# A change to a kernel

A Trainium2 kernel in raw Bass. Each change is traced through the code before it is run; then its result is given, and at the end why.

## The inputs

From the reference program:

~~~python
D_MODEL = 1024
BATCH = 1
SEQ = 256
DEPTH = 2
DEC_BATCH = 8
DEC_SEQ = 4
PAST_LEN = 256
PAGE_SIZE = 128
N_A_LAYERS = DEPTH // 2
N_B_LAYERS = DEPTH - N_A_LAYERS
GDN_DK = 128
GDN_DV = 128
GDN_HEADS = D_MODEL // GDN_DK
GDN_QK = GDN_HEADS * GDN_DK
GDN_VW = GDN_HEADS * GDN_DV
GDN_CONV_CH = 2 * GDN_QK + GDN_VW
GDN_IN = GDN_CONV_CH + GDN_VW + 2 * GDN_HEADS
CONV_W = 4
GDN_CHUNK = 64
DIFF_HEADS = 8
DIFF_DH = D_MODEL // (2 * DIFF_HEADS)
ROPE_THETA = 10000.0
Q_BLOCK = 128
N_GROUPS = 4
EXP_PER_GROUP = 8
N_EXPERTS = N_GROUPS * EXP_PER_GROUP
D_FF_EXPERT = 512
TOP_K = 2
MOE_BLOCK = 128
EPS = 1e-6
kernel_name = 'yoco_gdn_diffattn_hmoe_step'
F32 = jnp.float32
~~~

The reference program's inputs, by name, type and shape:

~~~text
x_prompt: float32 [1, 256, 1024]
x_sample: float32 [8, 4, 1024]
state_delta: float32 [1, 8, 8, 128, 128]
state_conv: float32 [1, 8, 3, 3072]
cache_k: float32 [20, 128, 8, 128]
cache_v: float32 [20, 128, 8, 128]
page_table: int32 [8, 2]
norm_a: float32 [1, 1024]
w_in_a: float32 [1, 1024, 4112]
conv_w_a: float32 [1, 4, 3072]
a_log: float32 [1, 8]
dt_bias: float32 [1, 8]
onorm_a: float32 [1, 128]
w_out_a: float32 [1, 1024, 1024]
kv_norm: float32 [1024]
w_kv: float32 [1024, 2048]
norm_b: float32 [1, 1024]
w_q_b: float32 [1, 1024, 1024]
lam_b: float32 [1, 4, 64]
subln_b: float32 [1, 128]
w_out_b: float32 [1, 1024, 1024]
norm_m: float32 [2, 1024]
w_rg: float32 [2, 1024, 4]
b_rg: float32 [2, 4]
w_re: float32 [2, 1024, 32]
b_re: float32 [2, 32]
w_gate_e: float32 [2, 32, 1024, 512]
w_up_e: float32 [2, 32, 1024, 512]
w_down_e: float32 [2, 32, 512, 1024]
final_norm: float32 [1024]
~~~

## The kernel

This version passes the check below. Parts that the changes do not touch are left out, as marked.

~~~python
import math
from contextlib import ExitStack
import numpy as np
import concourse.bass as bass
from concourse import mybir
F32 = mybir.dt.float32
U32 = mybir.dt.uint32
I32 = mybir.dt.int32
ACT = mybir.ActivationFunctionType
ALU = mybir.AluOpType
AX = mybir.AxisListType
D_MODEL = 1024
SEQ = 256
DEC_BATCH = 8
DEC_SEQ = 4
PAST_LEN = 256
PAGE_SIZE = 128
N_PAGES = PAST_LEN // PAGE_SIZE
# ... lines 19 to 24 left out
DH = 64
N_GROUPS = 4
EXP_PER_GROUP = 8
N_EXPERTS = 32
D_FF_EXPERT = 512
TOP_K = 2
EPS = 1e-6
LAYERS = 2
T_DEC = DEC_BATCH * DEC_SEQ
T_ALL = SEQ + T_DEC
TILE_ROWS = [128, 128, T_DEC]
TOK_TILES = len(TILE_ROWS)
KT = D_MODEL // 128
FT = D_FF_EXPERT // 128
SLOTS = 64
MAIN_GROUPS = N_EXPERTS // 2
OVER_LEVELS = -(-T_ALL // SLOTS) - 1
OVER_GROUPS = -(-((TOP_K * T_ALL) // SLOTS - 1) // 2)
FAR = 1e30
NOWHERE = 1024.0
SLOT_COUNT = 9
# ... lines 46 to 68 left out
ACC_COLS = CW_COLS - (CONV_W - 1)
# ... lines 70 to 89 left out
def gdn_phase(nc, m):
    ctx, sems = ExitStack(), []
    with ctx:
        def sb(name, shape, dt=F32):
            return ctx.enter_context(nc.sbuf_tensor(f"gdn_{name}", shape, dt))
        def sem(name):
            sems.append(nc.alloc_semaphore(f"gdn_{name}"))
            return sems[-1]
        NT, rows, H = TOK_TILES, TILE_ROWS, HEADS
        at = [slice(128 * t, 128 * t + rows[t]) for t in range(NT)]
        resid, ident, ones = m["resid"], m["ident"], m["ones"]
        norm_b, sq, xn = (m["ring"][1][:, 1, D_MODEL * j:D_MODEL * (j + 1)] for j in range(3))
        oT = m["ring"][0][:, 0, 0:H * T_ALL].rearrange("p (h t) -> p h t", h=H)
        osum = m["ring"][1][:, 1, 0:H * T_ALL].rearrange("p (h t) -> p h t", h=H)
        ss = sb("ss", [128, NT])
# ... lines 105 to 112 left out
        G = sb("G", [128, NT, H])
# ... lines 114 to 133 left out
        D = sb("D", [128, T_ALL])
# ... lines 135 to 156 left out
        w_out = m["ring"][2][:].rearrange("p a n -> p (a n)").rearrange("p (h n) -> p h n", h=H)
        B = [ctx.enter_context(nc.psum_tensor(f"gdn_bank{i}", [128, 512], F32)) for i in range(8)]
# ... lines 159 to 167 left out
        slot_in = [s["q_in"], s["k_in"], s["v_in"], s["z_in"]]
# ... lines 169 to 394 left out
        def _(dve):
            V = nc.vector
            st = {"base": 0, "n": 0}
            def link(ins):
                st["n"] += 1
                ins.then_inc(s["v"], 1)
                dve.wait_ge(s["v"], st["base"] + st["n"])
# ... lines 402 to 406 left out
            V.tensor_scalar(ss[:, :], ss[:, :], 1.0 / D_MODEL, EPS, ALU.mult, ALU.add).then_inc(s["mean_made"], 1)
# ... lines 408 to 414 left out
                V.scalar_tensor_tensor(xn[0:r, :], resid[0:r, t, :], ss[0:r, t:t + 1], norm_b[0:r, :], ALU.mult, ALU.mult).then_inc(s["normed"], 1)
                dve.wait_ge(s["xT_made"], 2 * t + 1)
                V.tensor_copy(xT[:, 0:4, at[t]], B[0][:, :].rearrange("p (k r) -> p k r", k=4)[:, :, 0:r]).then_inc(s["xT_kept"], 1)
# ... lines 418 to 487 left out
            def chain(h, prepare, projected):
                first = isinstance(h, int) and h == 0
# ... lines 490 to 591 left out
                    V.tensor_tensor(resid[0:r, t, 512 * j:512 * j + 512], resid[0:r, t, 512 * j:512 * j + 512], out[0:r, :], ALU.add).then_inc(s["out_kept"], 1)
            dve.wait_ge(s["out_kept"], 2 * NT)
        @block.tensor
        def _(pe):
            T = nc.tensor
            xv = xn[:, :].rearrange("p (c k) -> p k c", k=KT)
# ... lines 598 to 611 left out
            def project(h, j, lo=0, hi=KT):
                if lo == 0:
                    first = isinstance(h, int) and h == 0
# ... lines 615 to 643 left out
            def chain(h, prepare, projected):
                first = isinstance(h, int) and h == 0
# ... lines 646 to 788 left out
def attn_constants():
    c = {}
    half = DH // 2
# ... lines 792 to 804 left out
    col = np.arange(64)
# ... lines 806 to 809 left out
def attn_phase(nc, m):
    ctx, sems = ExitStack(), []
    with ctx:
        def sb(name, shape, dt=F32):
            return ctx.enter_context(nc.sbuf_tensor(f"at_{name}", shape, dt))
        def sem(name):
            sems.append(nc.alloc_semaphore(f"at_{name}"))
            return sems[-1]
        NT, rows, H = TOK_TILES, TILE_ROWS, HEADS
# ... lines 819 to 834 stand in the diff
        aTu = sb("aT", [128, 2, 3, 128])
        mxu = sb("mx", [128, 2, 4])
        smu = sb("sm", [128, 2, 4])
# ... lines 838 to 901 stand in the diff
                        page = sp.value_load(pages[0:1, bass.ds(4 * pair + 2 * b + i, 1)], min_val=0, max_val=N_PHYS - 1)
                        if later and b == 0 and i == 0:
                            if j == 0:
                                sp.wait_ge(s["KT_made"], 8 * pair)
                            else:
# ... lines 907 to 934 stand in the diff
                if later(pair):
                    pool.wait_ge(s["S_made"], pair)
                nc.gpsimd.tensor_copy(QBs[:, :, :, :], QB[:, bass.ds(2 * pair, 2), :, :]).then_inc(s["QBs_made"], 1)
# ... lines 938 to 940 left out
            def cut(i, u):
                h = 2 * i + u
                if later(i):
                    pool.wait_ge(s["qk_T"], h - 1)
                e = bass.ds(256 * i + 128 * u, 128)
                nc.gpsimd.tensor_copy(qk_h[:, u, 0, :, :], q_t[:, 0:2, e]).then_inc(s["sliced"], 1)
                nc.gpsimd.tensor_copy(qk_h[:, u, 1, :, :], k_t[:, 0:2, e]).then_inc(s["sliced"], 1)
# ... lines 948 to 954 left out
        def _(act):
            A = nc.scalar
            act.wait_ge(s["squares"], 1)
            for t in range(NT):
# ... lines 959 to 972 stand in the diff
                A.copy(XK[:, b, :, PAST_LEN:], B[5][:, 0:256].rearrange("p (h r) -> p h r", h=H)).then_inc(s["dT_kept"], 1)
            def samples(pair):
                for b in range(2):
                    for j in (1, 3):
                        act.wait_ge(s["KT_made"], 8 * pair + 4 * b + j + 1)
                        if later(pair) and b == 0 and j == 1:
                            act.wait_ge(s["S_made"], pair)
                        A.copy(XK[:, b, 2 * j:2 * j + 2, 0:PAST_LEN], B[4 + j][:, :].rearrange("p (h r) -> p h r", h=2)).then_inc(s["KT_kept"], 1)
                act.wait_ge(s["S_kept"], pair + 1)
                A.activation(P[:, 0:T_ALL], P[:, 0:T_ALL], ACT.Exp, bias=mx[:, 1:2], scale=DH ** -0.5, accum_out=sm[:, 0:1]).then_inc(s["S_exp"], 1)
# ... lines 983 to 986 left out
            A.activation(rot[:, 0:256], B[0][:, 0:256], ACT.Sqrt, scale=1.0 / DK, bias=m["eps"][:, 0:1]).then_inc(s["od_root"], 1)
            def turned(i, u):
                act.wait_ge(s["qk_T"], 2 * i + u + 1)
                A.copy(qkT[:, u, 0, :], B[4 + u][:, 0:256]).then_inc(s["qkT_kept"], 1)
                A.copy(qkT[:, u, 1, :], B[4 + u][:, 256:512]).then_inc(s["qkT_kept"], 1)
            def heads(i, more):
                for u in range(2):
                    act.wait_ge(s["sc_kept"], 2 * i + u + 1)
                    for t in range(2):
                        for c in range(2):
                            lo = SCORES * c + 128 * t
                            n = 128 * (t + 1)
                            A.activation(Pu[:, u, lo:lo + n], Pu[:, u, lo:lo + n], ACT.Exp, bias=mxu[:, u, 2 * t + c:2 * t + c + 1],
                                         scale=DH ** -0.5, accum_out=smu[:, u, 2 * t + c:2 * t + c + 1]).then_inc(s["sc_exp"], 1)
# ... lines 1001 to 1003 left out
                for u in range(2):
                    act.wait_ge(s["paT_made"], 2 * i + u + 1)
# ... lines 1006 to 1011 stand in the diff
            heads(0, True)
# ... lines 1013 to 1019 stand in the diff
                    act.wait_ge(s["onT_made"], 2 * t + j + 1)
                    A.activation(oT[:, 4 * j:4 * j + 4, at[t]], B[2 * t + j][:, :].rearrange("p (h r) -> p h r", h=4), ACT.Copy, scale=subln[:, 0:1]).then_inc(s["onT_kept"], 1)
        @block.vector
        def _(dve):
            V = nc.vector
            st = {"base": 0, "n": 0}
            def link(ins):
                st["n"] += 1
# ... lines 1028 to 1062 stand in the diff
                for a in range(2):
                    V.tensor_tensor(y[:, :, a, :], x[:, :, a, :], c, ALU.mult)
                    last = V.tensor_tensor(z[:, :, a, :], x[:, :, 1 - a, :], sn, ALU.mult)
                    if a:
                        link(last)
# ... lines 1068 to 1078 stand in the diff
                for h in range(H):
                    V.tensor_copy(QB[64 * c:64 * c + 64, :, h, 32 * c + 4 * h:32 * c + 4 * h + 4],
                                  qTd[64 * c:64 * c + 64, h, :].rearrange("p (b q) -> p b q", q=DEC_SEQ)).then_inc(s["QB_made"], 1)
            pre = st["n"]
            def samples(pair):
                for b in range(2):
                    for j in (0, 2):
                        dve.wait_ge(s["KT_made"], 8 * pair + 4 * b + j + 1)
                        if later(pair) and b == 0 and j == 0:
                            dve.wait_ge(s["S_made"], pair)
                        V.tensor_copy(XK[:, b, 2 * j:2 * j + 2, 0:PAST_LEN], B[4 + j][:, :].rearrange("p (h r) -> p h r", h=2)).then_inc(s["KT_kept"], 1)
# ... lines 1090 to 1095 left out
                V.tensor_scalar(mx[:, 1:2], mx[:, 0:1], -(DH ** -0.5), None, ALU.mult).then_inc(s["S_kept"], 1)
# ... lines 1097 to 1099 left out
                V.tensor_scalar(P[:, 0:T_ALL], P[:, 0:T_ALL], sm[:, 1:2], None, ALU.mult).then_inc(s["a_made"], 1)
# ... lines 1101 to 1124 left out
            def scores(i, u):
# ... lines 1126 to 1132 left out
                V.tensor_scalar(mxu[:, u, :], mxu[:, u, :], -(DH ** -0.5), None, ALU.mult).then_inc(s["sc_kept"], 1)
            def weights(i, u):
                dve.wait_ge(s["sc_exp"], 8 * i + 4 * u + 4)
                link(V.reciprocal(smu[:, u, :], smu[:, u, :]))
                for t in range(2):
                    last = V.tensor_scalar(smu[:, u, 2 * t + 1:2 * t + 2], smu[:, u, 2 * t + 1:2 * t + 2], lam[:, 2:3], None, ALU.mult)
                link(last)
                parts = [(Pu[:, u, 128 * t:128 * t + 128 * (t + 1)], Pu[:, u, SCORES + 128 * t:SCORES + 128 * t + 128 * (t + 1)]) for t in range(2)]
                for t in range(2):
                    last = V.tensor_scalar(parts[t][1], parts[t][1], smu[:, u, 2 * t + 1:2 * t + 2], None, ALU.mult)
                link(last)
                for t in range(2):
                    last = V.scalar_tensor_tensor(parts[t][0], parts[t][0], smu[:, u, 2 * t:2 * t + 1], parts[t][1], ALU.mult, ALU.add)
                last.then_inc(s["pa_made"], 1)
            def heads(i):
                for u in range(2):
                    scores(i, u)
                for u in range(2):
                    weights(i, u)
# ... lines 1152 to 1155 left out
                heads(i)
                assert st["n"] == P_STEPS, st["n"]
# ... lines 1158 to 1211 stand in the diff
            for j, src in ((4, q_t), (5, k_t)):
                for h in range(H):
                    last = T.transpose(B[j][:, 32 * h:32 * h + 32], src[0:T_DEC, 2, 128 * h:128 * h + 128], ident[0:T_DEC, 0:T_DEC])
            last.then_inc(s["dT_made"], 1)
            pe.wait_ge(s["dT_kept"], 3)
            def samples(pair):
# ... lines 1218 to 1243 left out
                for b in range(2):
                    for f in range(2):
                        for i in range(N_PAGES + 1):
                            for h in range(4 * f, 4 * f + 4):
                                values = Vc[:, b, i, 128 * h:128 * h + 128] if i < N_PAGES else v_t[0:T_DEC, 2, 128 * h:128 * h + 128]
                                weights = aT[:, i, 32 * b:32 * b + 32] if i < N_PAGES else aT[0:T_DEC, 2, 32 * b:32 * b + 32]
                                lane = 32 * (h % 4)
# ... lines 1251 to 1275 left out
            def heads(i, more, following):
                for u in range(2):
# ... lines 1278 to 1281 left out
                    for t in range(2):
                        for c in range(2):
                            lane = slice(64 * c, 64 * c + 64)
# ... lines 1285 to 1298 left out
                for u in range(2):
# ... lines 1300 to 1309 left out
                    T.matmul(out[:, 128:256], aTu[:, u, 2, :], v_t[:, 1, e], start=False, stop=True).then_inc(s["o_made"], 1)
# ... lines 1311 to 1316 left out
            for t in range(2):
                pe.wait_ge(s["on_made"], t + 1)
                for j in range(2):
                    for h in range(4):
                        last = T.transpose(B[2 * t + j][:, 128 * h:128 * h + 128], o_t[:, t, 128 * (4 * j + h):128 * (4 * j + h) + 128], ident[:, :])
# ... lines 1322 to 1334 stand in the diff
    ctx, sems = ExitStack(), []
    with ctx:
        def sb(name, shape, dt=F32):
            return ctx.enter_context(nc.sbuf_tensor(f"moe{layer}_{name}", shape, dt))
        def pb(name, shape, dt=F32):
            return ctx.enter_context(nc.psum_tensor(f"moe{layer}_{name}", shape, dt))
        def sem(name):
            sems.append(nc.alloc_semaphore(f"moe{layer}_{name}"))
            return sems[-1]
        NT, rows = TOK_TILES, TILE_ROWS
        at = [slice(128 * t, 128 * t + rows[t]) for t in range(NT)]
        resid, ident, ones = m["resid"], m["ident"], m["ones"]
        norm_b, w_router, norm_T, b_router = m["norm_row"], m["w_router"], m["norm_col"], m["b_router"]
        slots = m["slots"]
        sb("late_slots", [128, SLOT_COUNT - 6, SLOT_COLS])
        xn = sb("xn", [128, NT, D_MODEL])
        xrT = sb("xrT", [128, KT, T_ALL])
        ss = sb("ss", [128, NT])
        rstd = sb("rstd", [128, NT])
# ... lines 1354 to 1364 left out
        both = sb("both", [128, NT, N_EXPERTS])
        ktmp = sb("ktmp", [128, TOP_K, NT, N_EXPERTS])
        lane = sb("lane", [128, NT, N_EXPERTS])
# ... lines 1368 to 1371 left out
        table = sb("table", [128, 2, MAIN_GROUPS], U32)
        gate = sb("gate", [128, TOP_K, NT])
        gden = sb("gden", [128, NT])
        ratio = sb("ratio", [128, NT])
        gate_last = sb("gate_last", [128, TOP_K, NT])
        selT = sb("selT", [128, T_ALL])
        rank = sb("rank", [128, NT, N_EXPERTS])
        counts = sb("counts", [128, N_EXPERTS])
        nover = sb("nover", [128, N_EXPERTS])
        cend = sb("cend", [128, N_EXPERTS])
        cstart = sb("cstart", [128, N_EXPERTS])
# ... lines 1383 to 1385 left out
        oge = sb("oge", [128, TOP_K, NT, OVER_GROUPS + 1])
        olow = sb("olow", [128, TOP_K, NT])
        colhot_o = sb("colhot_o", [128, TOP_K, NT, OVER_GROUPS])
        entry_o = sb("entry_o", [128, TOP_K, NT, 2, OVER_GROUPS])
        place_o = sb("place_o", [128, TOP_K, NT, 128])
        table_o = sb("table_o", [128, 2, OVER_GROUPS], U32)
        obf = sb("obf", [1, 2 * OVER_GROUPS, N_EXPERTS])
        ovalf = sb("ovalf", [1, 2 * OVER_GROUPS + 2])
        ngf = sb("ngf", [1, 4])
        steer = sb("steer", [1, 2 * OVER_GROUPS + 2], I32)
        rows_in = sb("rows_in", [128, 1], U32)
        rows_out = sb("rows_out", [128, 1], U32)
        xr_flat = xrT[:].rearrange("p k r -> p (k r)")
        xn_flat = xn[:].rearrange("p t d -> p (t d)")
        xg = xr_flat[:, 0:1024]
        xgT = xr_flat[:, 1024:2048].rearrange("p (k r) -> p k r", k=KT)
        silu, hid = xn_flat[:, 0:512], xn_flat[:, 512:1024]
# ... lines 1403 to 1405 left out
        back = slots[:, 6:8, :].rearrange("p a n -> p (a n)")[:, 0:NT * TOP_K * D_MODEL].rearrange("p (t k d) -> p t k d", t=NT, k=TOP_K)
# ... lines 1407 to 1428 left out
        slot_in = m["slot_in"][layer]
        xn_dram, y_dram = m["xn_dram"], m["y_dram"][layer]
        y_rows = y_dram.rearrange("(t k) d -> t k d", k=TOP_K)
        y_flat = y_dram.rearrange("(p a) (b d) -> p (a b) d", p=96, d=512)
        W = m["expert_views"][layer]
        LAST = MAIN_GROUPS - 1
        def fill(p):
            return 16 * (p // SLOT_COUNT + 1)
# ... lines 1437 to 1447 stand in the diff
                slot = p % SLOT_COUNT
                ahead = 0 if turns is None else turns * 3
# ... lines 1450 to 1452 left out
                else:
                    expert = bass.ds(turns * 6 + (2 * g + i % 2), 1)
                sp.dma_start(slots[:, slot:slot + 1, :], W[i // 2][:, expert, :]).then_inc(slot_in[slot], 16)
# ... lines 1456 to 1489 left out
        def _(pool):
            P = nc.gpsimd
# ... lines 1492 to 1595 left out
        def _(dve):
            V = nc.vector
            n = [0]
            def link(ins):
                n[0] += 1
                ins.then_inc(s["v"], 1)
                dve.wait_ge(s["v"], n[0])
# ... lines 1603 to 1607 left out
                    V.tensor_copy(xrT[:, 4 * j:4 * j + 4, at[t]], ps_xT[t][:, j, :, 0:rows[t]]).then_inc(s["xT_kept"], 1)
# ... lines 1609 to 1613 left out
                V.scalar_tensor_tensor(xn[0:r, t, :], resid[0:r, t, :], rstd[0:r, t:t + 1], norm_b[0:r, :], ALU.mult, ALU.mult).then_inc(s["normed"], 1)
# ... lines 1615 to 1744 left out
            for h in range(2):
                for t in range(NT):
# ... lines 1747 to 1749 left out
                    half = resid[0:r, t, 512 * h:512 * h + 512]
# ... lines 1751 to 1765 left out
        def _(pe):
            T = nc.tensor
            def transposes(t):
                xv = resid[0:rows[t], t, :].rearrange("p (c k) -> p k c", k=KT)
# ... lines 1770 to 1855 left out
            with pe.Fori(0, 4) as j:
                for c in range(3):
                    slot, filled = pieces(c + 1)
                    later = [j * 32 + f for f in filled]
# ... lines 1860 to 1886 left out
def final_phase(nc, m):
    ctx, sems = ExitStack(), []
    with ctx:
        def sem(name):
            sems.append(nc.alloc_semaphore(f"fin_{name}"))
            return sems[-1]
        NT, rows = TOK_TILES, TILE_ROWS
        norm_b = ctx.enter_context(nc.sbuf_tensor("fin_norm", [128, D_MODEL], F32))
        sq = ctx.enter_context(nc.sbuf_tensor("fin_sq", [128, D_MODEL], F32))
        ss = ctx.enter_context(nc.sbuf_tensor("fin_ss", [128, NT], F32))
        cleared, squares, mean_made, roots, inverse, norm_in, normed, stored = (sem(n) for n in (
# ... lines 1898 to 1900 left out
        def _(sp):
            sp.dma_start(norm_b[:], m["final_norm"].rearrange("(a d) -> a d", a=1).broadcast_to([128, D_MODEL])).then_inc(norm_in, 16)
            for t in range(NT):
                sp.wait_ge(normed, t + 1)
                dst = m["y_prompt"][0, 128 * t:128 * t + 128, :] if t < 2 else m["y_sample"].rearrange("b l d -> (b l) d")
# ... lines 1906 to 1917 left out
        def _(dve):
            nc.vector.memset(ss[:], 1.0).then_inc(cleared, 1)
            dve.wait_ge(squares, NT)
            nc.vector.tensor_scalar(ss[:, :], ss[:, :], 1.0 / D_MODEL, EPS, ALU.mult, ALU.add).then_inc(mean_made, 1)
            dve.wait_ge(roots, 1)
            nc.vector.reciprocal(ss[:, :], ss[:, :]).then_inc(inverse, 1)
            dve.wait_ge(inverse, 1)
            dve.wait_ge(norm_in, 16)
            for t in range(NT):
                r = rows[t]
                nc.vector.scalar_tensor_tensor(m["resid"][0:r, t, :], m["resid"][0:r, t, :], ss[0:r, t:t + 1], norm_b[0:r, :],
                                               ALU.mult, ALU.mult).then_inc(normed, 1)
    nc.clear_and_free_semaphores(sems)
    nc.all_engine_barrier(sem_only=True)
def decoder_step(nc, m, shapes):
    m["xn_dram"] = nc.dram_tensor("xn_rows", (T_ALL, D_MODEL), F32, kind="Internal").ap()
    m["y_dram"] = [nc.dram_tensor(f"expert_rows{i}", (TOP_K * T_ALL, D_MODEL), F32, kind="Internal").ap() for i in range(LAYERS)]
    with ExitStack() as ctx:
        def sb(name, shape):
            return ctx.enter_context(nc.sbuf_tensor(name, shape, F32))
        width = sum(shapes.values())
        consts_at = SBUF_START + 4 * TOK_TILES * D_MODEL
        slots_at = (consts_at + 4 * width + 31) // 32 * 32
        fenced = slots_at + 4 * 6 * SLOT_COLS
        sb("fence", [128, (fenced - nc.sbuf_base) // 4])
        inputs_cols = D_MODEL + KT * (N_GROUPS + N_EXPERTS) + KT + N_GROUPS + N_EXPERTS
        inputs_at = (nc.sbuf_usable_end - 4 * inputs_cols) // 32 * 32
# ... lines 1945 to 1950 stand in the diff
        m["w_router"] = inputs[:, D_MODEL:start].rearrange("p (k n) -> p k n", k=KT)
        m["norm_col"] = inputs[:, start:start + KT]
        m["b_router"] = inputs[:, start + KT:start + KT + N_GROUPS + N_EXPERTS]
# ... lines 1954 to 1964 left out
        m["slot_in"] = [[ctx.enter_context(nc.semaphore(f"slot{n}_in_{i}")) for n in range(SLOT_COUNT)] for i in range(LAYERS)]
        m["router_in"] = [ctx.enter_context(nc.semaphore(f"router_in_{i}")) for i in range(LAYERS)]
        def prefetch(eng, layer, pieces):
            for p in pieces:
                e = 2 * (p // 6) + p % 2
                eng.dma_start(m["slots"][:, p:p + 1, :], m["expert_views"][layer][p % 6 // 2][:, e:e + 1, :]).then_inc(m["slot_in"][layer][p], 16)
        def router_inputs(eng, layer):
            done = m["router_in"][layer]
            eng.dma_start(m["norm_row"], m["norm_m"][layer:layer + 1, :].broadcast_to([128, D_MODEL])).then_inc(done, 16)
            eng.dma_start(m["norm_col"], m["norm_m"][layer].rearrange("(p t) -> p t", t=KT)).then_inc(done, 16)
            eng.dma_start(m["w_router"][:, :, 0:N_GROUPS], m["w_rg"][layer].rearrange("(p t) n -> p t n", t=KT)).then_inc(done, 16)
# ... lines 1976 to 1981 stand in the diff
        moe_phase(nc, m, 0)
        attn_phase(nc, m)
        moe_phase(nc, m, 1)
        final_phase(nc, m)
_OUTS = [("y_prompt", (1, SEQ, D_MODEL)), ("y_sample", (DEC_BATCH, DEC_SEQ, D_MODEL)),
         ("sd_prompt", (1, 1, HEADS, DK, DK)), ("sc_prompt", (1, 1, CONV_W - 1, CONV_CH)),
         ("k_prompt", (1, SEQ, HEADS, 2 * DH)), ("v_prompt", (1, SEQ, HEADS, 2 * DH)),
         ("sd_sample", (1, DEC_BATCH, HEADS, DK, DK)), ("sc_sample", (1, DEC_BATCH, CONV_W - 1, CONV_CH)),
# ... lines 1990 to 2007 left out
~~~

## The check

Each version is built for the chip and then run in the instruction-level simulator with its race detector on. The run must end, and the outputs must be finite and agree with the reference within bounds. A version can fail by a data race, a semaphore race, a deadlock, NaN or inf, wrong values, a read of memory that it has not written, or a refusal by the build. The simulator fills memory that was never written with NaN and refuses most reads of bytes that still belong to an earlier tile.

## Change 1, to the kernel above

~~~diff
--- before.py
+++ after.py
@@ -819,16 +819,16 @@
         at = [slice(128 * t, 128 * t + rows[t]) for t in range(NT)]
         resid, ident, ones = m["resid"], m["ident"], m["ones"]
         ss = sb("ss", [128, NT])
-        gains = sb("gains", [128, 2, KT])
+        rstd = sb("rstd", [128, NT])
+        cosr = sb("cosr", [128, NT, DH // 2])
+        sinr = sb("sinr", [128, NT, DH // 2])
+        gains, subln, lam_in, pages = m["gains"], m["subln"], m["lam_in"], m["pages"]
         kvq = [sb(n, [128, NT, D_MODEL]) for n in ("k", "v", "q")]
         k_t, v_t, q_t = kvq
         rot = sb("rot", [128, 512])
         rot2 = sb("rot2", [128, 512])
-        lam_in = sb("lam_in", [128, 4, DH])
         lam = sb("lam", [128, 4])
         coef = sb("coef", [128, 1])
-        pages = sb("pages", [1, DEC_BATCH * N_PAGES], I32)
-        subln = sb("subln", [128, 1])
         qTd = sb("qTd", [128, H, T_DEC])
         QBs = sb("QBs", [128, 2, H, 64])
         Pu = sb("P", [128, 2, SCORES * 2])
@@ -838,64 +838,43 @@
         P, aT, mx, sm = Pu[:, 0], aTu[:, 0], mxu[:, 0], smu[:, 0]
         o_ss = sb("o_ss", [128, 2, H])
         qkT = sb("qkT", [128, 2, 2, 256])
+        o_junk = sb("o_junk", [128, 2, 128])
         oT = sb("oT", [128, H, T_ALL])
         XK = sb("XK", [128, 2, KT, T_ALL])
         qk_h = XK[:].rearrange("p x k r -> p (x k r)")[:, 0:1024].rearrange("p (u j t e) -> p u j t e", u=2, j=2, t=2)
         o_t = q_t
         flat = [m["ring"][n][:].rearrange("p a n -> p (a n)") for n in range(3)]
-        wslot = [flat[0][:, 0:4096], flat[0][:, 4096:], flat[1][:, 0:4096]]
-        wslot = [w.rearrange("p (k n) -> p k n", k=KT) for w in wslot]
-        xh = flat[2][:, 0:1024]
-        sq = flat[2][:, 1024:2048]
-        QB = flat[1][:, 4096:].rearrange("p (b h r) -> p b h r", b=DEC_BATCH, h=H)
-        Kc = flat[2][:, 0:4096].rearrange("p (b i n) -> p b i n", b=2, i=N_PAGES)
-        Vc = flat[2][:, 4096:].rearrange("p (b i n) -> p b i n", b=2, i=N_PAGES)
-        w_out = flat[0].rearrange("p (h n) -> p h n", h=H)
-        o_sq = P[:, 0:512]
+        wslot = [m["slots"][:, n, :].rearrange("p (k n) -> p k n", k=KT) for n in range(6)]
+        Kc = flat[0][:, 0:4096].rearrange("p (b i n) -> p b i n", b=2, i=N_PAGES)
+        Vc = flat[0][:, 4096:].rearrange("p (b i n) -> p b i n", b=2, i=N_PAGES)
+        QB = flat[1][:, 0:4096].rearrange("p (b h r) -> p b h r", b=DEC_BATCH, h=H)
+        w_out = flat[2].rearrange("p (h n) -> p h n", h=H)
+        sq = Pu[:].rearrange("p u n -> p (u n)")[:, 0:1024]
         BB = [ctx.enter_context(nc.psum_tensor(f"at_pair{i}", [128, 2, 512], F32)) for i in range(2)]
         B = [BB[0][:, 0, :], BB[0][:, 1, :], BB[1][:, 0, :], BB[1][:, 1, :]]
         B += [ctx.enter_context(nc.psum_tensor(f"at_bank{i}", [128, 512], F32)) for i in range(4, 8)]
         s = {n: sem(n) for n in (
-            "consts_in w0_in w1_in w2_in squares mean_made roots xh_made xT_made xT_kept lam_in lam_out kv_made kv_kept rotated q_rotated stored "
+            "w0_in w1_in w2_in w3_in w4_in w5_in squares roots inverse turns_made xT_made xT_kept lam_in lam_out kv_made kv_kept rotated q_rotated stored "
             "dT_made dT_kept QB_clear QB_made K0_in V0_in KT_made KT_kept QBs_made S_made S_kept S_exp a_made aT_made aT_kept od_made od_kept "
             "rows_kept od_T od_sq od_sum od_root od_done sliced qk_T qkT_kept sc_made sc_kept sc_exp pa_made paT_made paT_kept o_made o_kept on_sq on_root on_made onT_made onT_kept "
             "wout_in out_made out_kept v").split()}
         w_kv = m["w_kv"].rearrange("(p t) n -> p t n", t=KT)
         w_q = m["w_q_b"][0].rearrange("(p t) n -> p t n", t=KT)
         w_src = [w_kv[:, :, 0:D_MODEL], w_kv[:, :, D_MODEL:], w_q]
-        slot_in = [s["w0_in"], s["w1_in"], s["w2_in"]]
+        slot_in = [s[f"w{n}_in"] for n in range(6)]
         outs = [(m["k_prompt"][0].rearrange("l h e -> l (h e)"), m["k_sample"].rearrange("b l h e -> (b l) (h e)")),
                 (m["v_prompt"][0].rearrange("l h e -> l (h e)"), m["v_sample"].rearrange("b l h e -> (b l) (h e)"))]
         caches = [m["cache_k"].rearrange("n s h e -> s n (h e)"), m["cache_v"].rearrange("n s h e -> s n (h e)")]
         PAIRS = DEC_BATCH // 2
-        def kbank(t):
-            return (B[0], B[1], B[2])[t]
-        def vbank(t):
-            return (B[3], B[4], B[5])[t]
-        def qbank(t):
-            return (B[6], B[7], B[0])[t]
+        kbanks, vbanks, qbanks, few = (B[5], B[6]), (B[7], B[0]), (B[1], B[2]), B[3]
         def later(step):
             return not (isinstance(step, int) and step == 0)
         block = ctx.enter_context(nc.Block())
         @block.sync
         def _(sp):
-            sp.dma_start(gains[:, 0, :], m["kv_norm"].rearrange("(p t) -> p t", t=KT)).then_inc(s["consts_in"], 16)
-            sp.dma_start(gains[:, 1, :], m["norm_b"][0].rearrange("(p t) -> p t", t=KT)).then_inc(s["consts_in"], 16)
-            sp.dma_start(lam_in[:].rearrange("p a d -> p (a d)"), m["lam_b"].rearrange("a l d -> a (l d)").broadcast_to([128, 4 * DH])).then_inc(s["consts_in"], 16)
-            sp.dma_start(subln[:], m["subln_b"].rearrange("a v -> v a")).then_inc(s["consts_in"], 16)
-            sp.dma_start(pages[:], m["page_table"].rearrange("(a b) i -> a (b i)", a=1)).then_inc(s["consts_in"], 16)
-            def weights(half, first=False):
+            for half in range(2):
                 for j in range(3):
-                    if not first:
-                        sp.wait_ge(s["kv_made"], 9 * half - 6 + 3 * j)
-                    sp.dma_start(wslot[j], w_src[j][:, :, 512 * half:512 * half + 512]).then_inc(slot_in[j], 16)
-            weights(0, True)
-            weights(1)
-            for j in range(2):
-                for t in range(NT):
-                    sp.wait_ge((s["rotated"], s["kv_kept"])[j], 6)
-                    dst = outs[j][0][at[t], :] if t < 2 else outs[j][1]
-                    sp.dma_start(dst, kvq[j][0:rows[t], t, :]).then_inc(s["stored"], 16)
+                    sp.dma_start(wslot[3 * half + j], w_src[j][:, :, 512 * half:512 * half + 512]).then_inc(slot_in[3 * half + j], 16)
             def cache(j, pair, later):
                 for b in range(2):
                     for i in range(N_PAGES):
@@ -907,28 +886,35 @@
                                 sp.wait_ge(s["od_made"], pair)
                         dst = (Kc, Vc)[j][:, b, i, :]
                         sp.dma_start(dst, caches[j][:, bass.ds(page, 1), :].rearrange("s o n -> s (o n)")).then_inc((s["K0_in"], s["V0_in"])[j], 16)
-            sp.wait_ge(s["consts_in"], 16 * 5)
-            sp.wait_ge(s["xT_made"], 2 * NT)
+            sp.wait_ge(m["attn_in"], 16 * 5)
+            sp.wait_ge(s["kv_made"], 7)
             cache(0, 0, False)
             cache(1, 0, False)
+            for j in range(2):
+                for t in range(NT):
+                    sp.wait_ge((s["rotated"], s["kv_kept"])[j], 6)
+                    dst = outs[j][0][at[t], :] if t < 2 else outs[j][1]
+                    sp.dma_start(dst, kvq[j][0:rows[t], t, :]).then_inc(s["stored"], 16)
+            sp.wait_ge(s["kv_made"], 14)
+            sp.dma_start(w_out, m["w_out_b"][0].rearrange("(h p) n -> p h n", p=128)).then_inc(s["wout_in"], 16)
+            m["prefetch"](sp, 1, (3,))
             with sp.Fori(1, PAIRS) as pair:
                 cache(0, pair, True)
                 cache(1, pair, True)
-            sp.wait_ge(s["kv_made"], 18)
-            sp.dma_start(w_out, m["w_out_b"][0].rearrange("(h p) n -> p h n", p=128)).then_inc(s["wout_in"], 16)
             sp.wait_ge(s["QBs_made"], PAIRS)
             sp.wait_ge(s["S_made"], PAIRS)
             m["router_inputs"](sp, 1)
-            m["prefetch"](sp, 1, (2, 3))
+            m["prefetch"](sp, 1, (0, 2))
             sp.wait_ge(s["od_made"], PAIRS)
-            m["prefetch"](sp, 1, (4, 5))
+            m["prefetch"](sp, 1, (1,))
             sp.wait_ge(s["stored"], 16 * 2 * NT)
             sp.wait_ge(s["onT_kept"], 4)
             m["prefetch"](sp, 1, (6, 7, 8))
-            sp.wait_ge(s["out_made"], 2 * NT)
-            m["prefetch"](sp, 1, (0, 1))
+            sp.wait_ge(s["out_made"], 5)
+            m["prefetch"](sp, 1, (4, 5))
         @block.gpsimd
         def _(pool):
+            pool.wait_ge(s["kv_made"], 7)
             nc.gpsimd.memset(QB[:, :, :, :], 0.0).then_inc(s["QB_clear"], 1)
             pool.wait_ge(s["QB_made"], 2 * H)
             def queries(pair):
@@ -959,14 +945,15 @@
                 r = rows[t]
                 A.activation(sq[0:r, :], resid[0:r, t, :], ACT.Square, accum_out=ss[0:r, t:t + 1]).then_inc(s["squares"], 1)
                 act.wait_ge(s["squares"], t + 2)
-            act.wait_ge(s["mean_made"], 1)
-            A.activation(ss[:, :], ss[:, :], ACT.Sqrt).then_inc(s["roots"], 1)
+            A.activation(rstd[:, :], ss[:, :], ACT.Sqrt, scale=1.0 / D_MODEL, bias=m["eps"][:, 0:1]).then_inc(s["roots"], 1)
             act.wait_ge(s["lam_in"], 1)
             A.activation(lam[:, 0:2], lam[:, 0:2], ACT.Exp).then_inc(s["lam_out"], 1)
+            act.wait_ge(s["inverse"], 1)
             for half in range(2):
-                for t in range(NT):
-                    act.wait_ge(s["kv_made"], 9 * half + 3 + t + 1)
-                    A.copy(v_t[0:rows[t], t, 512 * half:512 * half + 512], vbank(t)[0:rows[t], :]).then_inc(s["kv_kept"], 1)
+                for t in (0, 1, 2):
+                    act.wait_ge(s["kv_made"], 7 * half + (3, 4, 7)[t])
+                    src = vbanks[t] if t < 2 else few
+                    A.activation(v_t[0:rows[t], t, 512 * half:512 * half + 512], src[0:rows[t], :], ACT.Copy, scale=rstd[0:rows[t], t:t + 1]).then_inc(s["kv_kept"], 1)
             act.wait_ge(s["dT_made"], 1)
             A.copy(qTd[:, :, :], B[4][:, 0:256].rearrange("p (h r) -> p h r", h=H)).then_inc(s["dT_kept"], 1)
             for b in range(2):
@@ -1006,6 +993,8 @@
                     A.copy(aTu[:, u, :, :], B[6 + u][:, 0:384].rearrange("p (j r) -> p j r", j=3)).then_inc(s["paT_kept"], 1)
                 for u in range(2):
                     act.wait_ge(s["o_made"], 2 * i + u + 1)
+                    for t in range(2):
+                        A.activation(o_junk[:, t, :], B[4 + u][:, 128 * t:128 * t + 128], ACT.Square, accum_out=o_ss[:, t, bass.ds(2 * i + u, 1)]).then_inc(s["on_sq"], 1)
                     A.copy(o_t[:, 0:2, bass.ds(256 * i + 128 * u, 128)], B[4 + u][:, 0:256].rearrange("p (t e) -> p t e", t=2)).then_inc(s["o_kept"], 1)
             for u in range(2):
                 turned(0, u)
@@ -1013,7 +1002,7 @@
             with act.Fori(1, H // 2 - 1) as i:
                 heads(i, True)
             heads(H // 2 - 1, False)
-            act.wait_ge(s["on_sq"], 1)
+            act.wait_ge(s["on_sq"], 2 * H)
             A.activation(o_ss[:, :, :], o_ss[:, :, :], ACT.Sqrt, scale=1.0 / DK, bias=m["eps"][:, 0:1]).then_inc(s["on_root"], 1)
             for t in range(2):
                 for j in range(2):
@@ -1028,35 +1017,34 @@
                 ins.then_inc(s["v"], 1)
                 dve.wait_ge(s["v"], st["base"] + st["n"])
             V.memset(ss[:], 1.0).then_inc(s["squares"], 1)
-            dve.wait_ge(s["consts_in"], 16 * 5)
+            dve.wait_ge(m["attn_in"], 16 * 5)
+            for x in range(2):
+                for t in range(NT):
+                    for j in range(2 if t < 2 else 1):
+                        dve.wait_ge(s["xT_made"], 2 * t + j + 1)
+                        w = 4 if t < 2 else KT
+                        V.tensor_tensor(XK[:, x, 4 * j:4 * j + w, at[t]], B[2 * t + j][:, 0:w * rows[t]].rearrange("p (k r) -> p k r", k=w),
+                                        gains[:, x, 4 * j:4 * j + w].unsqueeze(2).broadcast_to([128, w, rows[t]]), ALU.mult).then_inc(s["xT_kept"], 1)
             for j in range(2):
                 link(V.tensor_tensor(lam_in[:, 2 * j, :], lam_in[:, 2 * j, :], lam_in[:, 2 * j + 1, :], ALU.mult))
                 ins = V.tensor_reduce(lam[:, j:j + 1], lam_in[:, 2 * j, :], AX.X, ALU.add)
                 ins.then_inc(s["lam_in"], 1) if j else link(ins)
-            dve.wait_ge(s["squares"], NT + 1)
-            V.tensor_scalar(ss[:, :], ss[:, :], 1.0 / D_MODEL, EPS, ALU.mult, ALU.add).then_inc(s["mean_made"], 1)
             dve.wait_ge(s["roots"], 1)
-            link(V.reciprocal(ss[:, :], ss[:, :]))
-            for t in range(NT):
-                r = rows[t]
-                if t:
-                    dve.wait_ge(s["xT_made"], 2 * t)
-                V.tensor_scalar(xh[0:r, :], resid[0:r, t, :], ss[0:r, t:t + 1], None, ALU.mult).then_inc(s["xh_made"], 1)
-                for j in range(2):
-                    dve.wait_ge(s["xT_made"], 2 * t + j + 1)
-                    for x in range(2):
-                        V.tensor_tensor(XK[:, x, 4 * j:4 * j + 4, at[t]], B[j][:, :].rearrange("p (k r) -> p k r", k=4)[:, :, 0:r],
-                                        gains[:, x, 4 * j:4 * j + 4].unsqueeze(2).broadcast_to([128, 4, r]), ALU.mult).then_inc(s["xT_kept"], 1)
+            V.reciprocal(rstd[:, :], rstd[:, :]).then_inc(s["inverse"], 1)
+            dve.wait_ge(s["inverse"], 1)
+            for a, b in ((cosr, m["cos"]), (sinr, m["sin"])):
+                V.tensor_tensor(a[:], b, rstd[:, :].unsqueeze(2).broadcast_to([128, NT, DH // 2]), ALU.mult).then_inc(s["turns_made"], 1)
+            dve.wait_ge(s["turns_made"], 2)
             dve.wait_ge(s["lam_out"], 1)
             link(V.tensor_tensor(lam[:, 2:3], lam[:, 1:2], lam[:, 0:1], ALU.subtract))
             link(V.tensor_scalar(lam[:, 2:3], lam[:, 2:3], -LAM_INIT, None, ALU.add))
             link(V.scalar_tensor_tensor(coef[:, :], m["second_half"][:, :], lam[:, 2:3], m["first_half"][:, :], ALU.mult, ALU.add))
             link(V.tensor_scalar(subln[:, :], subln[:, :], 1.0 - LAM_INIT, None, ALU.mult))
-            def rotate(half, dst, bank, t):
+            def rotate(half, dst, bank, t, lane):
                 r = rows[t]
                 G = 512 // DH
-                x = bank[0:r, :].rearrange("p (g a d) -> p g a d", g=G, a=2)
-                c, sn = (a[0:r, t, :].unsqueeze(1).broadcast_to([r, G, DH // 2]) for a in (m["cos"], m["sin"]))
+                x = bank[lane:lane + r, :].rearrange("p (g a d) -> p g a d", g=G, a=2)
+                c, sn = (a[0:r, t, :].unsqueeze(1).broadcast_to([r, G, DH // 2]) for a in (cosr, sinr))
                 y = rot[0:r, :].rearrange("p (g a d) -> p g a d", g=G, a=2)
                 z = rot2[0:r, :].rearrange("p (g a d) -> p g a d", g=G, a=2)
                 o = dst[0:r, t, 512 * half:512 * half + 512].rearrange("p (g a d) -> p g a d", g=G, a=2)
@@ -1068,11 +1056,15 @@
                 V.tensor_tensor(o[:, :, 0, :], y[:, :, 0, :], z[:, :, 0, :], ALU.subtract)
                 V.tensor_tensor(o[:, :, 1, :], y[:, :, 1, :], z[:, :, 1, :], ALU.add).then_inc(s["rotated"] if dst is k_t else s["q_rotated"], 1)
             for half in range(2):
-                for j, (dst, bank, done) in enumerate(((k_t, kbank, s["rotated"]), (q_t, qbank, s["q_rotated"]))):
-                    for t in range(NT):
-                        dve.wait_ge(s["kv_made"], 9 * half + 6 * j + t + 1)
-                        rotate(half, dst, bank(t), t)
+                for dst, banks, done, lane, order in ((k_t, kbanks, s["rotated"], 32, (1, 2)), (q_t, qbanks, s["q_rotated"], 64, (5, 6))):
+                    for t in range(2):
+                        dve.wait_ge(s["kv_made"], 7 * half + order[t])
+                        rotate(half, dst, banks[t], t, 0)
                         dve.wait_ge(done, 3 * half + t + 1)
+                dve.wait_ge(s["kv_made"], 7 * half + 7)
+                for dst, done, lane in ((k_t, s["rotated"], 32), (q_t, s["q_rotated"], 64)):
+                    rotate(half, dst, few, 2, lane)
+                    dve.wait_ge(done, 3 * half + 3)
             dve.wait_ge(s["dT_kept"], 3)
             dve.wait_ge(s["QB_clear"], 1)
             for c in range(2):
@@ -1158,54 +1150,50 @@
             st["base"], st["n"] = (H // 2 - 1) * P_STEPS + pre, 0
             heads(H // 2 - 1)
             dve.wait_ge(s["o_kept"], H)
-            for t in range(2):
-                for j in range(2):
-                    v = o_t[:, t, 512 * j:512 * j + 512]
-                    link(V.tensor_tensor(o_sq, v, v, ALU.mult))
-                    ins = V.tensor_reduce(o_ss[:, t, 4 * j:4 * j + 4], o_sq.rearrange("p (h e) -> p h e", h=4), AX.X, ALU.add)
-                    ins.then_inc(s["on_sq"], 1) if t and j else link(ins)
             dve.wait_ge(s["on_root"], 1)
             link(V.reciprocal(o_ss[:], o_ss[:]))
             for t in range(2):
                 v = o_t[:, t, :].rearrange("p (h e) -> p h e", h=H)
                 V.tensor_tensor(v, v, o_ss[:, t, :].unsqueeze(2).broadcast_to([128, H, 128]), ALU.mult).then_inc(s["on_made"], 1)
-            for t in range(NT):
-                r = rows[t]
+            for t in range(2):
                 for j in range(2):
                     dve.wait_ge(s["out_made"], 2 * t + j + 1)
-                    V.tensor_tensor(resid[0:r, t, 512 * j:512 * j + 512], resid[0:r, t, 512 * j:512 * j + 512], B[4 + j][0:r, :], ALU.add).then_inc(s["out_kept"], 1)
-            dve.wait_ge(s["out_kept"], 2 * NT)
+                    V.tensor_tensor(resid[:, t, 512 * j:512 * j + 512], resid[:, t, 512 * j:512 * j + 512], B[4 + 2 * t + j][:, :], ALU.add).then_inc(s["out_kept"], 1)
+            dve.wait_ge(s["out_made"], 5)
+            for g in range(4):
+                V.tensor_tensor(resid[0:T_DEC, 2, 256 * g:256 * g + 256], resid[0:T_DEC, 2, 256 * g:256 * g + 256], B[0][32 * g:32 * g + 32, 0:256], ALU.add).then_inc(s["out_kept"], 1)
+            dve.wait_ge(s["out_kept"], 8)
         @block.tensor
         def _(pe):
             T = nc.tensor
-            xv = xh.rearrange("p (c k) -> p k c", k=KT)
-            for t in range(NT):
-                r = rows[t]
-                pe.wait_ge(s["xh_made"], t + 1)
-                if t:
-                    pe.wait_ge(s["xT_kept"], 4 * t)
+            for t in range(NT):
+                xv = resid[0:rows[t], t, :].rearrange("p (c k) -> p k c", k=KT)
                 for k in range(KT):
-                    last = T.transpose(B[k // 4][:, 128 * (k % 4):128 * (k % 4) + r], xv[0:r, k, :], ident[0:r, 0:r])
-                    if k % 4 == 3:
+                    bank, col = (B[2 * t + k // 4], 128 * (k % 4)) if t < 2 else (B[4], T_DEC * k)
+                    last = T.transpose(bank[:, col:col + rows[t]], xv[:, k, :], ident[0:rows[t], 0:rows[t]])
+                    if k % 4 == 3 and t < 2 or k == KT - 1:
                         last.then_inc(s["xT_made"], 1)
-            pe.wait_ge(s["xT_kept"], 4 * NT)
             for half in range(2):
                 for j in range(3):
-                    pe.wait_ge(slot_in[j], 16 * half + 16)
-                    for t in range(NT):
+                    pe.wait_ge(slot_in[3 * half + j], 16)
+                    for t in range(2):
                         if half:
-                            if j == 0:
-                                pe.wait_ge(s["q_rotated"] if t == 0 else s["rotated"], 3)
-                            elif j == 1:
-                                pe.wait_ge(s["kv_kept"], t + 1)
-                            else:
-                                pe.wait_ge(s["q_rotated"], 3)
-                        if j == 2 and t == 2:
-                            pe.wait_ge(s["rotated"], 3 * half + 1)
-                        bank = (kbank, vbank, qbank)[j](t)
+                            pe.wait_ge((s["rotated"], s["kv_kept"], s["q_rotated"])[j], t + 1)
+                        elif j < 2:
+                            pe.wait_ge(s["xT_kept"], ((2, 4), (5, 10))[j][t])
+                        bank = (kbanks, vbanks, qbanks)[j][t]
                         for k in range(KT):
-                            last = T.matmul(bank[0:rows[t], :], XK[:, 0 if j < 2 else 1, k, at[t]], wslot[j][:, k, :], start=(k == 0), stop=(k == KT - 1))
+                            last = T.matmul(bank[:, :], XK[:, 0 if j < 2 else 1, k, at[t]], wslot[3 * half + j][:, k, :], start=(k == 0), stop=(k == KT - 1))
                         last.then_inc(s["kv_made"], 1)
+                if half:
+                    pe.wait_ge(s["rotated"], 3)
+                    pe.wait_ge(s["q_rotated"], 3)
+                    pe.wait_ge(s["kv_kept"], 3)
+                for k in range(KT):
+                    for lane, j in ((0, 1), (32, 0), (64, 2)):
+                        last = T.matmul(few[lane:lane + T_DEC, :], XK[:, 0 if j < 2 else 1, k, at[2]], wslot[3 * half + j][:, k, :], start=(k == 0), stop=(k == KT - 1),
+                                        tile_position=(0, lane))
+                last.then_inc(s["kv_made"], 1)
             pe.wait_ge(s["q_rotated"], 6)
             pe.wait_ge(s["rotated"], 6)
             pe.wait_ge(s["kv_kept"], 6)
@@ -1322,13 +1310,16 @@
                     last.then_inc(s["onT_made"], 1)
             pe.wait_ge(s["onT_kept"], 4)
             pe.wait_ge(s["wout_in"], 16)
-            for t in range(NT):
-                if t:
-                    pe.wait_ge(s["out_kept"], 2 * t)
+            for t in range(2):
                 for j in range(2):
                     for h in range(H):
-                        last = T.matmul(B[4 + j][0:rows[t], :], oT[:, h, at[t]], w_out[:, h, 512 * j:512 * j + 512], start=(h == 0), stop=(h == H - 1))
+                        last = T.matmul(B[4 + 2 * t + j][:, :], oT[:, h, at[t]], w_out[:, h, 512 * j:512 * j + 512], start=(h == 0), stop=(h == H - 1))
                     last.then_inc(s["out_made"], 1)
+            for h in range(H):
+                for g in range(4):
+                    last = T.matmul(B[0][32 * g:32 * g + 32, 0:256], oT[:, h, at[2]], w_out[:, h, 256 * g:256 * g + 256], start=(h == 0), stop=(h == H - 1),
+                                    tile_position=(0, 32 * g))
+            last.then_inc(s["out_made"], 1)
     nc.clear_and_free_semaphores(sems)
     nc.all_engine_barrier(sem_only=True)
 def moe_phase(nc, m, layer):
@@ -1437,11 +1428,13 @@
         block = ctx.enter_context(nc.Block())
         @block.sync
         def _(sp):
+            for t in range(NT):
+                sp.wait_ge(s["normed"], t + 1)
+                sp.dma_start(xn_dram[128 * t:128 * t + rows[t], :], xn[0:rows[t], t, :]).then_inc(s["xn_stored"], 16)
             sp.wait_ge(s["zero_made"], 1)
             sp.dma_start(y_flat, zero[0:96, :].unsqueeze(1).broadcast_to([96, 12, 512])).then_inc(s["y_zeroed"], 16)
-            for t in range(NT):
-                sp.wait_ge(s["normed"], t + 1)
-                sp.dma_start(xn_dram[128 * t:128 * t + rows[t], :], xn[0:rows[t], t, :]).then_inc(s["xn_stored"], 16)
+            if layer == 0:
+                m["attn_inputs"](sp)
             def load(p, turns=None):
                 g, i = divmod(p, 6)
                 before, n = divmod(p - SLOT_COUNT, 6)[0], ((p - SLOT_COUNT) % 6) // 2
@@ -1945,6 +1938,14 @@
         m["resid"] = nc.alloc_sbuf_tensor_at("resid", [128, TOK_TILES, D_MODEL], F32, offset=SBUF_START)
         m["consts"] = nc.alloc_sbuf_tensor_at("consts", [128, width], F32, offset=consts_at)
         m["slots"] = nc.alloc_sbuf_tensor_at("slots", [128, SLOT_COUNT, SLOT_COLS], F32, offset=slots_at)
+        attn_cols = 2 * KT + 1 + 4 * DH
+        attn_at = (inputs_at - 4 * (attn_cols + DEC_BATCH * N_PAGES)) // 32 * 32
+        attn_in = nc.alloc_sbuf_tensor_at("attn_inputs", [128, attn_cols], F32, offset=attn_at)
+        m["gains"] = attn_in[:, 0:2 * KT].rearrange("p (x k) -> p x k", x=2)
+        m["subln"] = attn_in[:, 2 * KT:2 * KT + 1]
+        m["lam_in"] = attn_in[:, 2 * KT + 1:].rearrange("p (a d) -> p a d", a=4)
+        m["pages"] = nc.alloc_sbuf_tensor_at("pages", [1, DEC_BATCH * N_PAGES], I32, offset=attn_at + 4 * attn_cols)
+        m["attn_in"] = ctx.enter_context(nc.semaphore("attn_in"))
         inputs = nc.alloc_sbuf_tensor_at("router_inputs", [128, inputs_cols], F32, offset=inputs_at)
         m["norm_row"] = inputs[:, 0:D_MODEL]
         start = D_MODEL + KT * (N_GROUPS + N_EXPERTS)
@@ -1976,6 +1977,14 @@
             eng.dma_start(m["w_router"][:, :, N_GROUPS:], m["w_re"][layer].rearrange("(p t) n -> p t n", t=KT)).then_inc(done, 16)
             eng.dma_start(m["b_router"][:, 0:N_GROUPS], m["b_rg"][layer:layer + 1, :].broadcast_to([128, N_GROUPS])).then_inc(done, 16)
             eng.dma_start(m["b_router"][:, N_GROUPS:], m["b_re"][layer:layer + 1, :].broadcast_to([128, N_EXPERTS])).then_inc(done, 16)
+        def attn_inputs(eng):
+            done = m["attn_in"]
+            eng.dma_start(m["gains"][:, 0, :], m["kv_norm"].rearrange("(p t) -> p t", t=KT)).then_inc(done, 16)
+            eng.dma_start(m["gains"][:, 1, :], m["norm_b"][0].rearrange("(p t) -> p t", t=KT)).then_inc(done, 16)
+            eng.dma_start(m["lam_in"].rearrange("p a d -> p (a d)"), m["lam_b"].rearrange("a l d -> a (l d)").broadcast_to([128, 4 * DH])).then_inc(done, 16)
+            eng.dma_start(m["subln"], m["subln_b"].rearrange("a v -> v a")).then_inc(done, 16)
+            eng.dma_start(m["pages"][:], m["page_table"].rearrange("(a b) i -> a (b i)", a=1)).then_inc(done, 16)
+        m["attn_inputs"] = attn_inputs
         m["prefetch"] = prefetch
         m["router_inputs"] = router_inputs
         gdn_phase(nc, m)
~~~

### Trace

1. Hunks in order.
- Attention buffers: `rstd`, `cosr`, `sinr` and `o_junk` are new. `gains`, `subln`, `lam_in` and `pages` come from `m`. `sq` moves into `Pu`, weights take slots 0-5, and Kc, Vc, QB and `w_out` move.
- SP: six weight loads, then caches, stores, `w_out` and prefetches, with new thresholds. Pool: `kv_made` 7 before the QB memset.
- ACT: root with scale and eps, V scaled by `rstd`, squares of o into `o_junk` and `o_ss`.
- DVE: gains straight from raw transposes, `turns_made`, `rotate` with a lane, output adds from B4-B7 and B0.
- PE: transposes of `resid`, seven `kv_made` per half, packed matmuls into `few` (B3) and B0.
- MoE SP: xn stores before y zeroing, and attention inputs loaded in layer 0. `decoder_step`: fixed placements and `attn_in`.

2. Transposes. Tiles 0 and 1 fill B0,B1 and B2,B3. Tile 2 fills B4 columns 0 to 255 (8 × 32). `xT_made` rises 2+2+1=5, and the DVE waits are 1,2,3,4,5. `xT_kept` gains five for x=0, then five for x=1. PE waits 2 and 4 for K (x=0 tiles 0 and 1, into B5,B6), 5 for V tile 0 (B7), and 10 for V tile 1 (B0). Is B0 still being read for x=1? Ten covers that read, and also B1,B2,B3 used afterwards. It closes there.

3. Projection counts. Each half makes K 1,2; V 3,4; Q 5,6; few 7. ACT waits `7 * half + (3, 4, 7)[t]`, and DVE waits 1,2,5,6,7. In half 1 the waits reach 8,9,10,11,12,13,14. Reuse of B5/B6 waits for `rotated` 1/2, B7/B0 for `kv_kept` 1/2, B1/B2 for `q_rotated` 1/2, and `few` for 3 of each. DVE gives K t0,t1, Q t0,t1, then the few K and Q, so these counts identify the right reads and no cycle appears.

4. Packed banks. `few` uses lanes 0,32,64, each 32 partitions and 512 fp32 columns, with interleaved starts. The Trainium skill's PSUM page limits a start's clear to the bank and the quadrants written, so the three groups keep their bits. ACT reading lane 0 beside DVE reading lanes 32 and 64 touches different quadrants. The output's four B0 lanes of 256 columns follow the same rule. Each DVE add has one PSUM input and one SBUF input.

5. Normalisation. `ss` starts at 1.0, so the absent rows of tile 2 stay finite. ACT waits `squares` up to 4 and writes `rstd`. DVE inverts it and waits `inverse`, then builds `cosr` and `sinr` and waits `turns_made` 2. ACT waits `inverse` before scaling V. Q and K take the factor through the turns, per token. The algebra matches the old order.

6. Slots. Kc, Vc and QB replace slots 0,1,2 after `kv_made` 7, whose last matmuls include `few`. `w_out` and prefetch 3 replace slots 4,5,3 after 14. This relies on ring n being slots 2n and 2n+1; that definition is left out, but the old prefetch groups agree. Prefetches 0 and 2 wait `S_made` and `QBs_made`, 1 waits `od_made`, and 4,5 wait `out_made` 5, which is 4+1. Slots 6 to 8 wait stores and `onT_kept` 4, as before; `subln`, read by those copies, now lives elsewhere.

7. Inputs. SP issues five DMAs in layer 0, giving `attn_in` 80. SP waits 80 before reading pages, and DVE before the gains and lambda. The region has 273 columns (1092 bytes) plus 64 for pages, ending at or before `inputs_at`. The constants' width and several phase tensors are left out, so no space total can be formed. Pages start 1092 bytes in, a multiple of four, which suits int32.

8. MoE order. The y zeroing now waits behind `normed`. The owner of `zero` is left out; the printed lines show no wait from norming back to zeroing.

9. Output. `out_kept` gets 4 then 4, and the final wait is 8. B4-B7 follow `o_kept` through `on_made`; B0 follows `onT_kept` 4. `on_sq` gets two per head for eight heads, equal to the wait on `2 * H`. It closes.

10. `o_junk`. ACT executes `A.activation(o_junk[:, t, :], B[4 + u][:, 128 * t:128 * t + 128], ACT.Square, ...)` for u=0, t=0 and 1, then the o copy, then for u=1 the same two slices. The buffer has a t index and no u index. What orders u=0's write of bytes 0 to 511 before u=1's? Between them stands only `act.wait_ge(s["o_made"], 2 * i + u + 1)`, for i=0 a wait for 2. That is PE's count; u=1 uses B5 and its own `aTu` slice, so its data do not need ACT's u=0 square. No ACT wait on `on_sq` occurs before the final 16.

11. Could a hidden PE wait on `o_kept` close step 10? PE lines around the o matmuls are left out. The o outputs of the two heads sit in different banks, so nothing printed calls for one there. Across pairs (i=1, or the last pair 3) B4+u is reused, and its reuse needs o's copy kept, so an order through PE is plausible there.

12. Does same-engine write after write matter? The first ACT loop writes the shared `sq` three times and follows each with `act.wait_ge(s["squares"], t + 2)`; its `ss` columns are disjoint, so that wait serves the reused `sq`. The DVE code likewise waits `done` before reusing `rot`. The Trainium skill's PSUM page calls the ScalarE queue strict FIFO, which states issue order; it does not give the detector's rule for overlapping outputs. `o_ss` columns differ per head, so values are unaffected either way.

13. Weighing. Banks, slots, counts and algebra close. The remaining exposure is the unordered rewrite of `o_junk` between heads u=0 and u=1, met in every pair on any schedule if the detector compares same-engine writes. The kernel's own habit of waiting before reusing a scratch suggests it does. Space cannot be totalled and ranks lower. The forecast is a data race, with notable doubt.

Verdict before the run: it fails with a data race (chance of passing: 46 in 100).

### Result

The version was refused by the build.

~~~text
AssertionError: SBUF tensor pages_53 offset=223844 not aligned to 32
  line 2014, in kernel: decoder_step(nc, aps, {n: a.shape[1] for n, a in tables.items()})
  line 1947, in decoder_step: m["pages"] = nc.alloc_sbuf_tensor_at("pages", [1, DEC_BATCH * N_PAGES], I32, offset=attn_at + 4 * attn_cols)
~~~

## Trying a fix

The message is the allocator's assertion: a placed SBUF tensor must start at a multiple of 32, and `pages` starts at 223844, which leaves 4. Step 7 of the trace tested only for a multiple of four. The change added `attn_cols = 2 * KT + 1 + 4 * DH`, which is 16 + 1 + 256 = 273 columns, or 1092 bytes. `attn_at` is rounded down to 32 and equals 223844 - 1092 = 222752, but `offset=attn_at + 4 * attn_cols` adds 1092 unrounded, and 1092 leaves 4. The repair needs an aligned start between the end of `attn_inputs` and `inputs_at`. Counting 64 bytes back from the aligned `inputs_at` gives it without padding `attn_cols`, whose open-ended `lam_in` slice needs exactly 256 columns. The other printed rounded starts, `slots_at`, `inputs_at` and `attn_at`, are sound.

~~~diff
--- before.py
+++ after.py
@@ -1945,5 +1945,5 @@
         m["subln"] = attn_in[:, 2 * KT:2 * KT + 1]
         m["lam_in"] = attn_in[:, 2 * KT + 1:].rearrange("p (a d) -> p a d", a=4)
-        m["pages"] = nc.alloc_sbuf_tensor_at("pages", [1, DEC_BATCH * N_PAGES], I32, offset=attn_at + 4 * attn_cols)
+        m["pages"] = nc.alloc_sbuf_tensor_at("pages", [1, DEC_BATCH * N_PAGES], I32, offset=inputs_at - 4 * DEC_BATCH * N_PAGES)
         m["attn_in"] = ctx.enter_context(nc.semaphore("attn_in"))
         inputs = nc.alloc_sbuf_tensor_at("router_inputs", [128, inputs_cols], F32, offset=inputs_at)
~~~

With `attn_at` 222752, `inputs_at` comes to 223936, so `pages` starts at 223872, a multiple of 32, and ends exactly at `inputs_at`. `attn_inputs` ends at 223844, 28 bytes below it. The patch adds no bytes and changes no semaphore count. Faults hidden by the refusal remain possible: a phase's tensors reaching `attn_at`, and the rewrite of `o_junk` for u=1 with no wait on `on_sq`. Those two keep the odds near even. Chance of passing: 50 in 100.

The patched version failed with a data race.

~~~text
RaceCondition: Single-core race (core 0)
WRITE(moe0_place_o) without proper synchronization with prior op WRITE(attn_inputs_52) that updates attn_in to 16, but this WRITE only waited on attn_in >= 0. The prior op is SDMA packets on HWDGE queue of SP (qSPDynamicHW) engines 0,1,2,3,4,5,6,7,8,9,10,11,12,13,14,15 (#117 on engine 0).
Prior Instruction I-2211 :  SP DMACopy out=[dt.float32@attn_inputs_52_set:[[273, 128], [1, 8]]] in=[dt.float32@in_kv_norm_dram_set:[[8, 128], [1, 8]]] queue=qSPDynamicHW mode=Copy oob_is_err=True cce_op=AluOpType.bypass single_packet=False ant_dge_precooked=True  update:S[attn_in]+=16
[cut]
~~~

### A second try, on top of the first

The first try's cause was right: the alignment refusal is gone, and a fault that it hid shows. SP issues the `kv_norm` load into `attn_inputs` inside `moe_phase`, while `moe0_place_o` is written there with no wait on `attn_in`. The placement at `attn_at` reserves nothing against a phase's `sb` tensors. From `table_o` to `rows_out` the printed tensors after `place_o` take about 1280 bytes, so the moe stack likely passes `inputs_at`. By its printed sizes, and by the `S_made` wait before `router_inputs`, `XK` likely reaches there too, so delaying the load alone is not enough. Each input needs bytes that are its own: the attention stack supplies them, with `lam_in` in `o_junk`, which is idle until the heads. The load then moves behind the phase barrier. Step 10's unordered `o_junk` rewrite gets its `on_sq` wait.

~~~diff
--- before.py
+++ after.py
@@ -823,5 +823,7 @@
         cosr = sb("cosr", [128, NT, DH // 2])
         sinr = sb("sinr", [128, NT, DH // 2])
-        gains, subln, lam_in, pages = m["gains"], m["subln"], m["lam_in"], m["pages"]
+        gains = sb("gains", [128, 2, KT])
+        subln = sb("subln", [128, 1])
+        pages = sb("pages", [1, DEC_BATCH * N_PAGES], I32)
         kvq = [sb(n, [128, NT, D_MODEL]) for n in ("k", "v", "q")]
         k_t, v_t, q_t = kvq
@@ -840,4 +842,6 @@
         qkT = sb("qkT", [128, 2, 2, 256])
         o_junk = sb("o_junk", [128, 2, 128])
+        lam_in = o_junk[:].rearrange("p t (a d) -> p (t a) d", a=2)
+        m["gains"], m["subln"], m["lam_in"], m["pages"] = gains, subln[:], lam_in, pages
         oT = sb("oT", [128, H, T_ALL])
         XK = sb("XK", [128, 2, KT, T_ALL])
@@ -873,4 +877,5 @@
         @block.sync
         def _(sp):
+            m["attn_inputs"](sp)
             for half in range(2):
                 for j in range(3):
@@ -994,4 +999,6 @@
                 for u in range(2):
                     act.wait_ge(s["o_made"], 2 * i + u + 1)
+                    if u or later(i):
+                        act.wait_ge(s["on_sq"], 4 * i + 2 * u)
                     for t in range(2):
                         A.activation(o_junk[:, t, :], B[4 + u][:, 128 * t:128 * t + 128], ACT.Square, accum_out=o_ss[:, t, bass.ds(2 * i + u, 1)]).then_inc(s["on_sq"], 1)
@@ -1434,6 +1441,4 @@
             sp.wait_ge(s["zero_made"], 1)
             sp.dma_start(y_flat, zero[0:96, :].unsqueeze(1).broadcast_to([96, 12, 512])).then_inc(s["y_zeroed"], 16)
-            if layer == 0:
-                m["attn_inputs"](sp)
             def load(p, turns=None):
                 g, i = divmod(p, 6)
@@ -1939,11 +1944,4 @@
         m["consts"] = nc.alloc_sbuf_tensor_at("consts", [128, width], F32, offset=consts_at)
         m["slots"] = nc.alloc_sbuf_tensor_at("slots", [128, SLOT_COUNT, SLOT_COLS], F32, offset=slots_at)
-        attn_cols = 2 * KT + 1 + 4 * DH
-        attn_at = (inputs_at - 4 * (attn_cols + DEC_BATCH * N_PAGES)) // 32 * 32
-        attn_in = nc.alloc_sbuf_tensor_at("attn_inputs", [128, attn_cols], F32, offset=attn_at)
-        m["gains"] = attn_in[:, 0:2 * KT].rearrange("p (x k) -> p x k", x=2)
-        m["subln"] = attn_in[:, 2 * KT:2 * KT + 1]
-        m["lam_in"] = attn_in[:, 2 * KT + 1:].rearrange("p (a d) -> p a d", a=4)
-        m["pages"] = nc.alloc_sbuf_tensor_at("pages", [1, DEC_BATCH * N_PAGES], I32, offset=inputs_at - 4 * DEC_BATCH * N_PAGES)
         m["attn_in"] = ctx.enter_context(nc.semaphore("attn_in"))
         inputs = nc.alloc_sbuf_tensor_at("router_inputs", [128, inputs_cols], F32, offset=inputs_at)
~~~

No moe tensor shares bytes with the inputs while their loads are in flight, and `attn_in` still reaches 80. `lam_in` is finished before ACT passes `s["lam_in"]`, long before the first square. `on_sq` is asked for 4i + 2u, which earlier squares have supplied, so no cycle arises. The attention stack grows by 160 padded bytes, whose room cannot be totalled. That, the larger stack beside the router inputs and other hidden races keep the odds near even. Chance of passing: 55 in 100.

The patched version passed the check.

The run confirms that the patched version passes the check; it was not run on a chip. The patch cures both faults, but gives up the preload under layer 0's `moe_phase`. "Each input needs bytes that are its own" is false: `lam_in` shares `o_junk`. That `XK` reaches the region is a guess at left-out lines. The end of `moe_phase` is left out too, so the barrier behind which the loads move is read from the printed ends of the other phases. The move of storage and the `on_sq` wait were not tested alone, so neither is proven needed.

## Why change 1 failed

As called here, the builder takes only multiples of 32 as the offset given to `nc.alloc_sbuf_tensor_at`; that rule comes from the message. Before the change `pages` was an `sb` tensor, so the allocator chose its start.

The second fault is one of lifetime. Other phases' `sb` tensors stay off the bytes of a tensor placed at a fixed offset only where their stack does not reach them or something reserves them, as `fence` does for the first six slots. Nothing printed does so at `attn_at`. Here the loads' writes into `attn_inputs` would be ordered before the write to `moe0_place_o` by a wait on their completion semaphore, or by an order built on such a wait. The printed moe lines have no wait on `attn_in`; its waits stand in the attention phase, which is too late for `moe0_place_o`. Before the change the five loads were issued inside the attention block, behind the `nc.all_engine_barrier` that ends a phase, into that phase's own tensors.

On a chip. The build refuses this version, so no program exists and nothing reaches a chip.

The trace in hindsight. Step 7 went wrong twice. It computed the right number, "Pages start 1092 bytes in, a multiple of four, which suits int32", and took element alignment to be enough. The element size is the Trainium skill's SBUF rule for operands; the allocator's rule is stricter. The printed code hinted at it: `slots_at`, `inputs_at` and `attn_at` are all rounded to 32, and only `pages` gets an addend that is not a multiple of 32. The step also checked the region against `inputs_at` and set the space total aside, but did not ask which phase tensors use those bytes while the loads are in flight. The first try's forecast named that risk, and its run bore it out.

Steps 10 to 13 forecast a race on `o_junk`. No message names that buffer: the build stopped first, then the race on `moe0_place_o` was reported, and the patched version orders the rewrite with a wait on `on_sq`. Whether the detector would have objected was not run. It could not come first against a certain refusal. Step 13 is also false in calling this rewrite "The remaining exposure": the offset of `pages` and the unreserved bytes at `attn_at` were both still open.

To carry over. When a change places tensors by hand with `alloc_sbuf_tensor_at`, reduce every offset modulo 32, including base plus size sums; a multiple of the element size is not enough for this allocator. Then ask, for each phase in which the bytes are live, which stack tensors may reach them.
